# A change to a kernel

A Trainium2 kernel in raw Bass. Each change is traced through the code before it is run; then its result is given, and at the end why.

## The inputs

From the reference program:

~~~python
D_MODEL = 1024
BATCH = 1
SEQ = 128
DEPTH = 2
DEC_BATCH = 1
DEC_SEQ = 1024
PAST_LEN = 128
GRID_W = 64
EPS = 1e-6
N_BRANCH = 3
FN_WIDTH = D_MODEL // 4
FN_GROUPS = 4
POOL_WINDOWS = (2, 4, 8, 16)
POOL_WIDTH = D_MODEL // 4
POOL_GC = POOL_WIDTH // len(POOL_WINDOWS)
N_HEADS = 8
QK_NOPE = D_MODEL // 16
QK_ROPE = D_MODEL // 32
V_DIM = D_MODEL // 16
Q_RANK = D_MODEL // 4
KV_RANK = D_MODEL // 8
ATT_WIDTH = N_HEADS * V_DIM
ROPE_THETA = 10000.0
Q_BLOCK = 128
IN_SIZES = (FN_WIDTH, FN_WIDTH, POOL_WIDTH, POOL_WIDTH, Q_RANK, KV_RANK, QK_ROPE, ATT_WIDTH, N_BRANCH * D_MODEL)
IN_WIDTH = sum(IN_SIZES)
kernel_name = "hybrid_fourier_pool_mla_diffusion_step"
_drawn_inputs = setup_inputs
def setup_inputs(seed: int = 0) -> dict:
    key = jax.random.key(seed)
    ks = jax.random.split(key, 24)
    f32 = jnp.float32
    def nrm(k, shape, s):
        return jax.random.normal(k, shape, f32) * s
    return {
        'x_prompt': nrm(ks[0], (BATCH, SEQ, D_MODEL), 1.0),
        'x_sample': nrm(ks[1], (DEC_BATCH, DEC_SEQ, D_MODEL), 1.0),
        'cache_ckv': nrm(ks[2], (DEC_BATCH, DEPTH, PAST_LEN, KV_RANK), 1.0),
        'cache_krope': nrm(ks[3], (DEC_BATCH, DEPTH, PAST_LEN, QK_ROPE), 1.0),
        'c': nrm(ks[4], (DEC_BATCH, D_MODEL), 1.0),
        'c_ctx': nrm(ks[5], (D_MODEL,), 1.0),
        'norm_g': 1.0 + nrm(ks[6], (DEPTH, D_MODEL), 0.02),
        'w_mod': nrm(ks[7], (DEPTH, D_MODEL, 3 * D_MODEL), 0.5 * D_MODEL ** -0.5),
        'b_mod': nrm(ks[8], (DEPTH, 3 * D_MODEL), 0.01),
        'w_in': nrm(ks[9], (DEPTH, D_MODEL, IN_WIDTH), D_MODEL ** -0.5),
        'pool_w': nrm(ks[10], (DEPTH, len(POOL_WINDOWS), POOL_GC, POOL_GC), POOL_GC ** -0.5),
        'pool_scale': 1.0 + nrm(ks[11], (DEPTH, POOL_WIDTH), 0.02),
        'q_norm_g': 1.0 + nrm(ks[12], (DEPTH, Q_RANK), 0.02),
        'w_q_up': nrm(ks[13], (DEPTH, Q_RANK, N_HEADS * (QK_NOPE + QK_ROPE)), Q_RANK ** -0.5),
        'kv_norm_g': 1.0 + nrm(ks[14], (DEPTH, KV_RANK), 0.02),
        'w_kv_up': nrm(ks[15], (DEPTH, KV_RANK, N_HEADS * (QK_NOPE + V_DIM)), KV_RANK ** -0.5),
        'w_br_a': nrm(ks[16], (DEPTH, FN_WIDTH, D_MODEL), FN_WIDTH ** -0.5),
        'w_br_b': nrm(ks[17], (DEPTH, POOL_WIDTH, D_MODEL), POOL_WIDTH ** -0.5),
        'w_br_c': nrm(ks[18], (DEPTH, ATT_WIDTH, D_MODEL), ATT_WIDTH ** -0.5),
        'w_out': nrm(ks[19], (DEPTH, D_MODEL, D_MODEL), D_MODEL ** -0.5),
        'final_norm_g': 1.0 + nrm(ks[20], (D_MODEL,), 0.02),
    }
def setup_inputs(seed=0):
    import zlib
    import numpy as np
    out = dict(_drawn_inputs(seed))
    spreads = {}
    factors = {'cache_ckv': 8.0,
     'cache_krope': 8.0,
     'norm_g': 2.944,
     'b_mod': 3.979,
     'pool_scale': 8.0,
     'q_norm_g': 8.0,
     'w_q_up': 2.746,
     'kv_norm_g': 2.918,
     'final_norm_g': 2.947}
    for name, (base, spread) in spreads.items():
        noise = np.random.default_rng([zlib.crc32(name.encode()), seed]).standard_normal(out[name].shape)
        drawn = base * np.exp(spread * noise) if base else spread * noise
        out[name] = __import__('jax').numpy.asarray(drawn.astype(out[name].dtype))
    for name, factor in factors.items():
        out[name] = (out[name] * factor).astype(out[name].dtype)
    return out
~~~

## The kernel

This version passes the check below. Parts that the changes do not touch are left out, as marked.

~~~python
import numpy as np
from concourse import mybir
from concourse.alu_op_type import AluOpType as ALU
F32 = mybir.dt.float32
F32R = mybir.dt.float32r
ACT = mybir.ActivationFunctionType
AX = mybir.AxisListType
P = 128
D = 1024
DEPTH = 2
SEQ = 128
LAT = 1024
PAST = 128
TOK = LAT + SEQ
TT = TOK // P
KF = D // P
CH = 384
NCH = TOK // CH
CT = CH // P
HEADS = 8
NOPE, ROPE, VDIM = 64, 32, 64
QR, KVR = 256, 128
KEYS = LAT + PAST + SEQ
KS = KEYS // P
EPS = 1e-6
# ... lines 26 to 32 stand in the diff
SAMPLE0, PROMPT0, POOLW = PAD, PAD + LAT + 2 * PAD, LAT + SEQ + 4 * PAD
KVW = 224
def make_tables():
    n = np.arange(P)
    def cs(r, length, scale):
        ang = 2 * np.pi * ((n[:, None] * (8 * n[None, :] + r)) % length) / length if length == LAT \
# ... lines 39 to 61 left out
    half = ROPE // 2
    freqs = (10000.0 ** (-np.arange(0, half, 2, dtype=np.float32) / half)).astype(np.float32)
# ... lines 64 to 76 left out
    for g, w in enumerate(WINDOWS):
        rows = slice(64 * (g % 2), 64 * (g % 2) + 64)
        for e, (start, length) in enumerate(((0, LAT), (LAT - PAD, LAT), (0, SEQ), (SEQ - PAD, SEQ))):
# ... lines 80 to 85 left out
def bank_plan():
    phases = []
    def add(layer, name, first, banks, count):
        phases.append(((layer, name), first, banks, count))
    add(0, "vec", 6, 1, 1)
    add(0, "mod", 0, 6, 16)
# ... lines 92 to 98 stand in the diff
        add(l, "seq", 6, 2, 12)
        add(l, "chan", 0, 6, 6)
        add(l, "pool", 0, 6, 6)
        add(l, "attn", 6, 2, len(attention_items()))
        add(l, "score", 0, 5, HEADS * (3 * TT - 2))
        add(l, "mixed", 5, 1, HEADS * GROUPS)
# ... lines 105 to 131 left out
K_CHUNKS = ((0, 512), (512, 1024), (1024, 1280))
# ... lines 133 to 157 left out
VALUE_PARTS = ((0, 9), (9, 10))
# ... lines 159 to 178 left out
def attention_items():
# ... lines 180 to 184 left out
    return {key: n for n, key in enumerate(order)}
def hybrid_step(nc, x_prompt, x_sample, cache_ckv, cache_krope, c, c_ctx, norm_g, w_mod, b_mod, w_in,
# ... lines 187 to 190 left out
    class Region:
        def __init__(self, start, size):
            self.at, self.end = start, start + size
        def put(self, name, shape, dt=F32):
            t = nc.alloc_sbuf_tensor_at(name, [P] + shape, dt, offset=self.at)
            self.at += (4 * int(np.prod(shape)) + 31) // 32 * 32
            assert self.at <= self.end, name
            return t
# ... lines 199 to 205 stand in the diff
        return Region(*starts[name])
    const = Region(at, 229344 - at)
    ident = const.put("ident", [P])
    ones = const.put("ones", [P])
    q_scale = const.put("q_scale", [TOK])
    rope_at = const.at
    rope = const.put("rope", [2, 8, ROPE])
    rot_tmp = const.put("rot_tmp", [8, ROPE])
    r = Region(rope_at, 3072)
    rinvT = r.put("sum_inv_rows", [2, 2 * P])
    mixed_out = r.put("mixed_out", [2 * P])
    r = Region(rope_at, 3072)
# ... lines 218 to 226 left out
    ssq = const.put("ssq", [CT])
    root = const.put("root", [CT])
    rinv = const.put("rinv", [CT])
    lat_ssq = const.put("lat_ssq", [2 * TT])
# ... lines 231 to 235 left out
    rowsum = const.put("rowsum", [2])
    sum_inv = const.put("sum_inv", [2])
    qtmp_at = const.at
    qtmp = const.put("q_value", [2, CH])
    r = Region(qtmp_at, 1536)
    gq_rows = r.put("gq_rows", [QR])
# ... lines 242 to 247 stand in the diff
    XL = r.put("xn_low", [KF, TOK], F32R)
    r = region("xy")
    qhatT = r.put("qhatT", [2, TOK])
    V = r.put("values", [KS, HEADS * VDIM])
    kT = r.put("kT", [2, 2, KEYS], F32R)
    dft_at = r.at
    qT = r.put("qT", [2, 2, TOK], F32R)
    P0 = r.put("probs0", [TOK])
    r = Region(dft_at, starts["xy"][0] + SZ_XY - dft_at)
# ... lines 257 to 259 left out
    H = region("r2").put("rows", [TT, D])
    Y = region("r2").put("merged", [KF, TOK])
    r = region("r2")
    atok = r.put("fourier_in", [TT, 256])
    winA = Region(r.at, 4 * TT * QR).put("winA", [POOLW])
    qlat = r.put("qlat", [TT, QR])
    winB = Region(r.at, 4 * 9 * KVW).put("winB", [POOLW])
    kvk = r.put("kvk", [KS, KVW])
    binp = r.put("pool_in", [2, POOLW])
    r = region("r2")
    PT = r.put("probsT", [2, 2, 9, 2 * P], F32R)
    ws = region("ws").put("split_ws", [2, 2, KF, P], F32R)
    r = region("ws")
    dft_sd = r.put("dft_sd", [8, 256])
    U = r.put("dft_u", [8, 256])
    r = region("ws")
    P1 = r.put("probs1", [TOK])
    vh = r.put("head_values", [KS, 4, VDIM], F32R)
    PTp = r.put("probsT_prompt", [2, P], F32R)
    r = region("ws")
    gateB = r.put("gate_rows", [2, D])
    finalB = r.put("final_rows", [D])
    tmpw = r.put("tmpw", [2, 256])
    r = region("s")
    wq_raw = r.put("wq_raw", [2, HEADS * (NOPE + ROPE)])
    wkv = r.put("wkv", [HEADS * P])
    ckvT = r.put("ckvT", [KEYS])
    wq = r.put("wq_head", [2, 2, P])
    r = region("s")
    xhat = r.put("xhat", [CT, D])
    vtmp = r.put("xn_value", [3, CH])
    r = region("s")
# ... lines 292 to 294 left out
    diag = Region(qtmp_at, 4 * 2 * CH).put("diag", [4, P])
    r = region("ws")
    vec_rows = r.put("vec_rows", [P])
    mod_flat = r.put("mod_flat", [16, P])
    PS = nc.alloc_psum_tensor("ps", [P, 8, 512], F32)
    sems = {}
    def S(name):
        if name not in sems:
            sems[name] = nc.alloc_semaphore(name)
        return sems[name]
    bank_full = [S(f"bank_full{b}") for b in range(8)]
    bank_free = [S(f"bank_free{b}") for b in range(8)]
    raw_in = [S(f"raw_in{s}") for s in range(4)]
    SMALL = 16 * 13
    attn = attention_items()
    def item(l, phase, n):
        first, banks, start = plan[(l, phase)]
        return first + n % banks, start[n % banks] + n // banks
    def pe_takes(pe, l, phase, n):
        b, use = item(l, phase, n)
# ... lines 315 to 317 left out
    def filled(eng, l, phase, n):
        b, use = item(l, phase, n)
        eng.wait_ge(bank_full[b], use + 1)
        return b
    def read_out(eng, l, phase, n):
        b, use = item(l, phase, n)
        eng.wait_ge(bank_free[b], use + 1)
    units = []
    unit_at = {}
    def unit(key, srcs, split, release):
        unit_at[key] = len(units)
        units.append((srcs, split, release))
    n_split = 0
    split_plan = []
    last_in = {}
    def split_unit(key, srcs, dest, release):
        nonlocal n_split
        unit(key, srcs, n_split, None)
# ... lines 336 to 352 stand in the diff
            for n in (later(u) if l == 0 else ()):
                lm, m = LATER[n]
                unit(("later", n), [(0, KF, wcols(w_mod, lm, m * P))], None, (16 * (n + 1),))
# ... lines 356 to 368 stand in the diff
        h, j = divmod(m, TT)
        if j == 8:
            return PTp[:, part:part + 1, :]
        return PT[:, (j // 2) % 2, part, 3 * gg:3 * gg + 3, (j % 2) * P:(j % 2) * P + P]
    def pair_values(pair, k0, k1):
        return V[:, k0:k1, pair * P:(pair + 1) * P].rearrange("p k (h v) -> p k h v", h=2)
# ... lines 375 to 377 left out
    def arrived(eng, n):
        eng.wait_ge(raw_in[n % 4], arrived_at[n])
    def load_units(sp, lo, hi):
        for n in range(lo, hi):
            srcs = units[n][0]
            if n >= 4:
                _, k, release = units[n - 4]
                if k is not None:
                    sp.wait_ge(S("split_low"), k + 1)
                elif len(release) == 1:
                    sp.wait_ge(S("mod_sum"), release[0])
# ... lines 389 to 395 stand in the diff
    def rows_arrived(eng, ch, times):
        eng.wait_ge(S(f"rows_in{ch}"), 16 * CT * times)
    def low_done(eng, n):
        eng.wait_ge(S("xn_low_even"), (n + 1) // 2)
        if n // 2:
# ... lines 401 to 410 left out
    def _(sp):
        sp.dma_start(ident[:], tab["ident"]).then_inc(S("ident_in"), 16)
        for row, src in ((0, b_mod[0].rearrange("(r p) -> r p", p=P)), (24, b_mod[1].rearrange("(r p) -> r p", p=P)),
# ... lines 414 to 417 left out
            sp.dma_start(vec_rows[row:row + src.shape[0], :], src).then_inc(S("vec_in"), 16)
        xs = x_sample[0].rearrange("(t p) d -> p t d", p=P)
        def load_rows(t):
            sp.dma_start(H[:, t, :], xs[:, t, :] if t < 8 else x_prompt[0]).then_inc(S(f"rows_in{t // CT}"), 16)
        load_units(sp, 0, 6)
        for t in range(CT):
            load_rows(t)
            load_units(sp, 6 + 3 * t, 9 + 3 * t)
        load_units(sp, 15, unit_at[("tok", 0, 2)])
        for dst, src in ((q_scale, "q_scale"), (edge, "edge"), (pool_mat, "vec_zero")):
            sp.dma_start(dst[:], tab[src]).then_inc(S("const_in"), 16)
        for t in range(CT, 2 * CT):
            load_rows(t)
        load_units(sp, unit_at[("tok", 0, 2)], unit_at[("tok", 0, 4)])
        for t in range(2 * CT, TT):
            load_rows(t)
        for l in range(DEPTH):
            for ch in range(NCH):
                low_done(sp, KF * ((l * NCH) + ch + 1))
                sl = slice(ch * CH, (ch + 1) * CH)
                sp.dma_start(park_hi[:, :, sl], XH[:, :, sl].bitcast(F32)).then_inc(S("parked"), 16)
                sp.dma_start(park_lo[:, :, sl], XL[:, :, sl].bitcast(F32)).then_inc(S("parked"), 16)
                if ch == 0:
                    load_units(sp, unit_at[("tok", l, 4)], unit_at[("tok", l, 5)] + 1)
            sp.dma_start(gq_rows[:], q_norm_g[l:l + 1, :].broadcast_to([P, QR])).then_inc(S("small_in"), 16)
            sp.dma_start(gkv_rows[:], kv_norm_g[l:l + 1, :].broadcast_to([P, KVR])).then_inc(S("small_in"), 16)
# ... lines 444 to 446 left out
            sp.dma_start(kvk[:, 8, 0:KVR], cache_ckv[0, l]).then_inc(S("small_in"), 16)
            for off in (128, 160, 192):
                sp.dma_start(kvk[:, 8, off:off + ROPE], cache_krope[0, l]).then_inc(S("small_in"), 16)
# ... lines 450 to 456 left out
            load_units(sp, unit_at[("feat", l, 0)], unit_at[("feat", l, 9)] + 1)
            sp.wait_ge(S("lat_ready"), l + 1)
            sp.dma_start(new_ckv[0, l], kvk[:, 9, 0:KVR]).then_inc(S("stored"), 16)
            sp.dma_start(new_krope[0, l], kvk[:, 9, KVR:KVR + ROPE]).then_inc(S("stored"), 16)
            sp.wait_ge(S("parked"), 16 * 6 * (l + 1))
            filled(sp, l, "feat", 29)
# ... lines 463 to 468 left out
            def back(full, parked, k0, k1, name, ch=None):
                sl = slice(0, TOK) if ch is None else slice(ch * CH, (ch + 1) * CH)
                sp.dma_start(full[:, k0:k1, sl].bitcast(F32), parked[:, k0:k1, sl]).then_inc(S(name), 16)
            filled(sp, l, "score", (HEADS - 1) * (3 * TT - 2) - 1)
            sp.wait_ge(S("v_ready"), HEADS * (l + 1))
            back(XH, park_hi, 0, KF, "xn_back")
            back(XL, park_lo, 3, 4, "xn_back")
            filled(sp, l, "score", HEADS * (3 * TT - 2) - 1)
            back(XL, park_lo, 0, 3, "xn_back")
            back(XL, park_lo, 4, 6, "xn_back")
            filled(sp, l, "attn", attn[("t", TILES - 2, 2)])
            for ch in range(NCH):
                back(XL, park_lo, 6, KF, f"xn_back{ch}", ch)
# ... lines 482 to 489 left out
            for t in range(TT):
                if l == 0:
                    src = xs[:, t, :] if t < 8 else x_prompt[0]
                else:
                    src = rows_mid[:, t, :]
                sp.dma_start(H[:, t, :], src).then_inc(S(f"rows_in{t // CT}"), 16)
            if l + 1 == DEPTH:
                sp.dma_start(finalB[:], final_norm_g.rearrange("(a d) -> a d", a=1).broadcast_to([P, D])).then_inc(S("final_in"), 16)
            hi = unit_at[("tok", l + 1, 3)] + 1 if l + 1 < DEPTH else len(units)
            load_units(sp, unit_at[("out", l, 4)], hi)
            if l + 1 < DEPTH:
                for t in range(TT):
                    sp.wait_ge(S("rows_added"), 4 * TT * l + 3 * TT + t + 1)
                    sp.dma_start(rows_mid[:, t, :], H[:, t, :]).then_inc(S(f"mid_out{t // CT}"), 16)
# ... lines 504 to 510 left out
    @block.scalar
    def _(act):
        a = nc.scalar
        def split_high(key):
            k = split_k[key]
            n, dest, free_after = split_plan[k]
# ... lines 517 to 523 stand in the diff
                if l == 0:
                    rows_arrived(act, ch, 1)
                else:
                    act.wait_ge(S("rows_added"), 4 * TT * (l - 1) + 3 * TT + t + 1)
                a.activation(xhat[:, tt, :], H[:, t, :], ACT.Square, accum_out=ssq[:, tt:tt + 1])\
                    .then_inc(S("squares"), 1)
        def norm_roots(l, ch):
            if ch:
                filled(act, l, "norm", ch * KF - 1)
            squares(l, ch)
            act.wait_ge(S("mean_sq"), l * NCH + ch + 1)
            a.activation(root[:], ssq[:], ACT.Sqrt).then_inc(S("roots"), 1)
        def norm_values(l, ch, f0, f1):
            for f in range(f0, f1):
# ... lines 538 to 544 left out
                for i, (cond, c0, c1) in enumerate(parts):
                    ins = a.activation(vtmp[:, n % 3, c0:c1], PS[:, b, c0:c1], ACT.Identity,
# ... lines 547 to 549 left out
        read_out(act, 0, "vec", 0)
        for cond in range(2):
            a.activation(silu_c[:, :, cond], vecT[:, 68 + 8 * cond:76 + 8 * cond], ACT.Silu).then_inc(S("silu_c"), 1)
        norm_roots(0, 0)
        split_high(("tok", 0, 0))
        norm_values(0, 0, 0, 4)
        split_high(("tok", 0, 1))
# ... lines 557 to 592 stand in the diff
                    a.activation(lat_root[:], lat_ssq[:], ACT.Sqrt).then_inc(S("lat_root"), 1)
                if 1 <= u < 9:
                    split_high(("feat", l, u + 1))
                for ch in range(NCH):
                    b = filled(act, l, "feat", 3 * u + ch)
                    if u < 2:
                        if ch == 0:
                            act.wait_ge(S("pads"), l + 1)
                        for cond, c0, c1 in cond_parts(ch):
                            o = SAMPLE0 + ch * CH if cond == 0 else PROMPT0 - c0
                            ins = a.activation(binp[:, u, o + c0:o + c1], PS[:, b, c0:c1], ACT.Copy)
# ... lines 604 to 608 left out
            for n in range(6):
                b = filled(act, l, "turn", n)
                kt, ch = n // 3, n % 3
                a.activation(qhatT[:, kt, ch * CH:(ch + 1) * CH], PS[:, b, 0:CH], ACT.Copy).then_inc(bank_free[b], 1)
            for s in range(KS):
                b = filled(act, l, "val", s)
                a.activation(V[:, s, :], PS[:, b, :], ACT.Copy).then_inc(bank_free[b], 1)
            for n in range(12):
                b = filled(act, l, "seq", n)
                a.activation(XR[:, n % 2, :, n // 2, :], PS[:, b, 0:256].rearrange("p (c m) -> p c m", c=2),
                             ACT.Copy).then_inc(bank_free[b], 1)
# ... lines 620 to 630 left out
            def turned_high(m, gg):
# ... lines 632 to 642 left out
                ins = a.activation(turned_place(m, gg, 0), PS[:, b, 0:n * P].rearrange("p (k c) -> p k c", k=n), ACT.Copy)
                if gg == n - 1:
# ... lines 645 to 649 left out
                    ins = a.activation(sums_place(m), PS[:, b, CH:CH + P], ACT.Copy)
                ins.then_inc(S("pt_high"), 1)
            def lift(hh, gr):
# ... lines 653 to 659 left out
                a.activation(mixed_out[rows, 0:w], PS[lows, b, 0:w], ACT.Copy).then_inc(S("lifted"), 1)
            def beside_high(kind, h, i):
                if kind == "q":
                    sl = slice(i * CH, (i + 1) * CH)
                    read_out(act, l, "attn", attn[(kind, h, i)])
                    if h >= 2 and i == 0:
                        filled(act, l, "score", (h - 1) * (3 * TT - 2) - 1)
                    a.activation(qT[:, h % 2, 0, sl], qtmp[:, i % 2, :], ACT.Copy).then_inc(S("q_high"), 1)
                elif kind == "k":
                    b = filled(act, l, "attn", attn[(kind, h, i)])
                    c0, c1 = K_CHUNKS[i]
                    a.activation(kT[0:NOPE, h % 2, 0, c0:c1], PS[0:NOPE, b, 0:c1 - c0], ACT.Copy)\
                        .then_inc(S("k_high"), 1)
            def values_high(pair, part):
                k0, k1 = VALUE_PARTS[part]
                if pair:
                    filled(act, l, "mixed", 2 * pair * GROUPS - 2 + part)
                else:
                    for n in (KS - 2, KS - 1):
                        read_out(act, l, "val", n)
                    filled(act, l, "seq", 11)
                a.activation(vh[:, k0:k1, 0:4:3, :], pair_values(pair, k0, k1), ACT.Copy).then_inc(S("v_high"), 1)
# ... lines 682 to 704 left out
            split_high(("gate", l, 0))
            split_high(("gate", l, 1))
            def y_high(ch, j):
# ... lines 708 to 712 left out
                a.activation(XH[:, j, sl], Y[:, j, sl], ACT.Copy).then_inc(S("y_high"), 1)
            for n in range(24):
                for ch in range(NCH):
                    b = filled(act, l, "gate", 3 * n + ch)
                    if 3 * n + ch >= 3:
                        read_out(act, l, "branch", 3 * n + ch - 3)
                    a.activation(sig[:, ch, :], PS[:, b, 0:CH], ACT.Sigmoid).then_inc(bank_free[b], 1)
                    if n == 23:
                        if ch == 0:
                            filled(act, l, "branch", 68)
                            split_high(("out", l, 0))
                            split_high(("out", l, 1))
                        for j in range(KF - 1):
                            y_high(ch, j)
                if n + 2 < 24:
                    split_high(("gate", l, n + 2))
# ... lines 729 to 731 left out
            for u in (2, 3):
                split_high(("out", l, u))
            for u in range(4, 8):
                split_high(("out", l, u))
            if l + 1 < DEPTH:
                split_high(("tok", l + 1, 0))
                split_high(("tok", l + 1, 1))
                norm_roots(l + 1, 0)
                norm_values(l + 1, 0, 0, KF)
            else:
                for ch in range(NCH):
                    act.wait_ge(S("roots"), DEPTH * NCH + ch)
                    squares(DEPTH, ch)
                    act.wait_ge(S("mean_sq"), DEPTH * NCH + ch + 1)
                    a.activation(root[:], ssq[:], ACT.Sqrt).then_inc(S("roots"), 1)
    @block.gpsimd
    def _(pool):
        g = nc.gpsimd
        def split_low(key):
            k = split_k[key]
# ... lines 752 to 758 stand in the diff
                pool.wait_ge(S("xn_high"), n + 1)
                sl = slice(ch * CH, (ch + 1) * CH)
                g.tensor_tensor(XL[:, f, sl], vtmp[:, (ch * KF + f) % 3, :], XH[:, f, sl].bitcast(F32),
                                ALU.subtract).then_inc(S("xn_low_even"), 1)
        g.memset(ones[:], 1.0).then_inc(S("ones"), 1)
        split_low(("tok", 0, 0))
        norm_low(0, 0, 0, 4)
        split_low(("tok", 0, 1))
# ... lines 767 to 775 stand in the diff
            for i, (o, w) in enumerate(((0, PAD), (SAMPLE0 + LAT, 2 * PAD), (PROMPT0 + SEQ, PAD))):
                ins = g.memset(binp[:, :, o:o + w], 0.0)
            ins.then_inc(S("pads"), 1)
            for u in range(2, 10):
                split_low(("feat", l, u))
            filled(pool, l, "turn", 13)
            for kt in range(2):
                read_out(pool, l, "feat", 3 * kt + 2)
# ... lines 784 to 803 left out
            def values_low(pair, part):
# ... lines 805 to 807 left out
                k0, k1 = VALUE_PARTS[part]
                g.tensor_tensor(vh[:, k0:k1, 1:3, :], pair_values(pair, k0, k1), vh[:, k0:k1, 0:4:3, :].bitcast(F32),
                                ALU.subtract).then_inc(S("v_ready"), 1)
            def q_low(h, i):
# ... lines 812 to 815 left out
                g.tensor_tensor(qT[:, h % 2, 1, sl], qtmp[:, i % 2, :], qT[:, h % 2, 0, sl].bitcast(F32), ALU.subtract)\
                    .then_inc(S("q_low"), 1)
            def gated(hh, gr):
# ... lines 819 to 827 left out
                g.tensor_tensor(x, sums, x, ALU.mult).then_inc(S("scaled"), 1)
                pool.wait_ge(S("scaled"), l * HEADS * GROUPS + G + 1)
                read_out(pool, l, "mixed", G)
                g.tensor_tensor(x, mixed_out[rows, 0:w], x, ALU.mult).then_inc(S("gated"), 1)
            read_out(pool, l, "feat", 29)
# ... lines 833 to 847 left out
            split_low(("gate", l, 0))
            split_low(("gate", l, 1))
            for j in range(KF):
                for b in range(3):
                    if 3 * j + b == 23:
                        split_low(("out", l, 0))
                        split_low(("out", l, 1))
                        for ch in range(NCH):
                            for jj in range(0, KF, 2):
                                sl = slice(ch * CH, (ch + 1) * CH)
                                pool.wait_ge(S("y_high"), l * NCH * KF + Y_PIECES.index((ch, jj)) + 1)
                                g.tensor_tensor(XL[:, jj, sl], Y[:, jj, sl], XH[:, jj, sl].bitcast(F32), ALU.subtract)\
                                    .then_inc(S("y_low_even"), 1)
                    if b:
                        for ch in range(NCH):
                            q = 6 * j + (b - 1) * 3 + ch
                            sl = slice(ch * CH, (ch + 1) * CH)
                            read_out(pool, l, "branch", (3 * j + b) * 3 + ch)
                            if b == 1:
                                read_out(pool, l, "branch", 3 * j * 3 + ch)
# ... lines 868 to 874 left out
            for u in (2, 3):
                split_low(("out", l, u))
            for p in range(4):
                for t in range(TT):
                    n = p * TT + t
                    if l + 1 < DEPTH and p == 3 and t in (1, 2):
                        split_low(("tok", l + 1, t - 1))
                    if t == 5 and p in (0, 1):
                        split_low(("out", l, 4 + 2 * p))
                        split_low(("out", l, 5 + 2 * p))
                    read_out(pool, l, "out", n)
                    if p == 0:
                        rows_arrived(pool, t // CT, l + 2)
                    dst = H[:, t, p * 256:(p + 1) * 256]
                    g.tensor_tensor(dst, dst, tmpw[:, n % 2, :], ALU.add).then_inc(S("rows_added"), 1)
                    if l + 1 < DEPTH and p == 3 and t in NORM_IN_OUT:
                        norm_low(l + 1, *NORM_IN_OUT[t])
    @block.vector
    def _(dve):
        v = nc.vector
        def norm_scale(l, ch, final=False):
            gch = l * NCH + ch
            dve.wait_ge(S("squares"), CT * (gch + 1))
            v.tensor_scalar(ssq[:], ssq[:], 1.0 / D, EPS, ALU.mult, ALU.add).then_inc(S("mean_sq"), 1)
# ... lines 899 to 903 left out
            for tt in range(CT):
                t = ch * CT + tt
                if final:
                    v.scalar_tensor_tensor(H[:, t, :], H[:, t, :], rinv[:, tt:tt + 1], finalB[:], ALU.mult,
                                           ALU.mult).then_inc(S("y_rows"), 1)
                else:
                    v.tensor_scalar(xhat[:, tt, :], H[:, t, :], rinv[:, tt:tt + 1], None, ALU.mult)\
                        .then_inc(S("xhat"), 1)
        def norm_dve(l, ch, f0=0, f1=KF):
            for f in range(f0, f1):
                n = ch * KF + f
                read_out(dve, l, "norm", n)
                if l and f == 0:
                    filled(dve, l - 1, "out", 3 * TT + ch * CT + CT - 1)
                sl = slice(ch * CH, (ch + 1) * CH)
                v.tensor_copy(XH[:, f, sl], vtmp[:, n % 3, :]).then_inc(S("xn_high"), 1)
                if f % 2:
                    dve.wait_ge(S("xn_high"), l * NCH * KF + n + 1)
                    v.tensor_tensor(XL[:, f, sl], vtmp[:, n % 3, :], XH[:, f, sl].bitcast(F32), ALU.subtract)\
                        .then_inc(S("xn_low_odd"), 1)
        def later_modulation(n):
# ... lines 925 to 930 left out
            read_out(dve, 0, *later_item(n))
            v.tensor_tensor(modT[:, l % 2, m, :], mod_pair[:], vecT[:, 24 * l + m:24 * l + m + 1].broadcast_to([P, 2]),
                            ALU.add).then_inc(S("mod_ready"), 1)
        def mod_products(n):
            nu = unit_at[("later", n)]
            arrived(dve, nu)
            for k in range(KF):
                for cond in range(2):
                    acc = mod_sums[:, n % 2, cond, :]
                    w = raw[:, nu % 4, k, :]
                    if k == 0:
                        v.tensor_scalar(acc, w, silu_c[:, k, cond:cond + 1], None, ALU.mult).then_inc(S("mod_sum"), 1)
                    else:
                        dve.wait_ge(S("mod_sum"), 16 * n + 2 * k + cond - 1)
                        v.scalar_tensor_tensor(acc, w, silu_c[:, k, cond:cond + 1], acc, ALU.mult, ALU.add)\
                            .then_inc(S("mod_sum"), 1)
        def scales(l):
            for cond in range(2):
                ins = v.scalar_tensor_tensor(scaleT[:, :, cond], modT[:, l % 2, 8:16, cond], 1.0,
                                             vecT[:, 48 + 8 * l:56 + 8 * l], ALU.add, ALU.mult)
# ... lines 951 to 953 left out
        read_out(dve, 0, "vec", 0)
# ... lines 955 to 962 left out
        read_out(dve, 0, "modt", 0)
        scales(0)
        norm_dve(0, 0)
        for l in range(DEPTH):
            for ch in (1, 2):
                norm_scale(l, ch)
                norm_dve(l, ch)
            dve.wait_ge(S("small_in"), SMALL * (l + 1))
# ... lines 971 to 987 stand in the diff
            kr = kvk[:, 0:8, KVR:KVR + ROPE]
            kr1 = kvk[:, 0:8, KVR + ROPE:KVR + 2 * ROPE]
            for hf in range(2):
                for a2 in range(2):
                    o = 16 * a2 + 8 * hf
                    oo = 16 * a2 + 8 * (1 - hf)
                    v.tensor_tensor(rot_tmp[:, :, o:o + 8], kr[:, :, oo:oo + 8], rope[:, 1, :, o:o + 8], ALU.mult)\
                        .then_inc(S("rope_rot"), 1)
            v.tensor_tensor(kr1, kr, rope[:, 0], ALU.mult).then_inc(S("rope_rot"), 1)
            dve.wait_ge(S("rope_rot"), 6 * l + 5)
            v.tensor_tensor(kr1, kr1, rot_tmp[:], ALU.add).then_inc(S("rope_rot"), 1)
            dve.wait_ge(S("rope_rot"), 6 * l + 6)
            v.tensor_copy(kvk[:, 0:8, KVR + 2 * ROPE:KVW], kr1)
            for o in (160, 192):
                v.tensor_copy(kvk[:, 9, o:o + ROPE], kvk[:, 9, KVR:KVR + ROPE])
# ... lines 1003 to 1005 left out
            for t in range(TT):
                v.scalar_tensor_tensor(qlat[:, t, :], qlat[:, t, :], lat_rinv[:, t:t + 1], gq_rows[:], ALU.mult, ALU.mult)
            for t in range(TT):
                s = t if t < 8 else 9
                ins = v.scalar_tensor_tensor(kvk[:, s, 0:KVR], kvk[:, s, 0:KVR], lat_rinv[:, TT + t:TT + t + 1],
                                             gkv_rows[:], ALU.mult, ALU.mult)
            ins.then_inc(S("lat_ready"), 1)
            filled(dve, l, "feat", 29)
# ... lines 1014 to 1019 left out
            half = 0.5 ** 0.5
            v.tensor_tensor(ss, atok[:, 0:4, :], atok[:, 4:8, :], ALU.add).then_inc(S("dft8"), 1)
            v.tensor_tensor(dd, atok[:, 0:4, :], atok[:, 4:8, :], ALU.subtract).then_inc(S("dft8"), 1)
            dve.wait_ge(S("dft8"), 8 * l + 2)
            v.tensor_tensor(atok[:, 0:2, :], ss[:, 0:2], ss[:, 2:4], ALU.add).then_inc(S("dft8"), 1)
            v.tensor_tensor(U[:, 4], ss[:, 0], ss[:, 2], ALU.subtract)
            v.tensor_tensor(U[:, 5], ss[:, 3], ss[:, 1], ALU.subtract)
            v.tensor_tensor(atok[:, 2], dd[:, 1], dd[:, 3], ALU.subtract).then_inc(S("dft8"), 1)
# ... lines 1028 to 1030 left out
            v.tensor_tensor(U[:, 1], atok[:, 0], atok[:, 1], ALU.subtract)
            v.scalar_tensor_tensor(U[:, 2], atok[:, 2], half, dd[:, 0], ALU.mult, ALU.add)
            v.scalar_tensor_tensor(U[:, 6], atok[:, 2], -half, dd[:, 0], ALU.mult, ALU.add).then_inc(S("dft8"), 1)
            v.scalar_tensor_tensor(U[:, 3], atok[:, 3], -half, dd[:, 2], ALU.mult, ALU.subtract).then_inc(S("dft8"), 1)
            v.scalar_tensor_tensor(U[:, 7], atok[:, 3], -half, dd[:, 2], ALU.mult, ALU.add).then_inc(S("dft8"), 1)
            for n in range(4):
# ... lines 1037 to 1042 left out
                for u in range(2):
                    ins = v.tensor_tensor(kT[NOPE:, u, 1, sl], PS[NOPE:, b, 0:w], kT[NOPE:, u, 0, sl].bitcast(F32),
                                          ALU.subtract)
                ins.then_inc(bank_free[b], 1)
            def head_weights(h):
# ... lines 1048 to 1050 left out
                c0 = h * (NOPE + ROPE)
                v.tensor_copy(wq[:, u, :, 0:96], wq_raw[:, :, c0:c0 + 96])
                for a2 in range(2):
                    for hf in range(2):
                        dst = wq[:, u, :, 96 + 16 * a2 + 8 * hf:104 + 16 * a2 + 8 * hf]
                        so = c0 + NOPE + 16 * a2 + 8 * (1 - hf)
                        ins = v.tensor_scalar(dst, wq_raw[:, :, so:so + 8], 1.0 if hf else -1.0, None, ALU.mult)
                ins.then_inc(S("wq_ready"), 1)
            def beside_dve(kind, h, i):
                b = filled(dve, l, "attn", attn[(kind, h, i)])
                if kind == "q":
# ... lines 1062 to 1065 left out
                    v.tensor_tensor(qtmp[:, i % 2, :], PS[:, b, 0:CH], q_scale[:, sl], ALU.mult).then_inc(bank_free[b], 1)
                elif kind == "k":
                    c0, c1 = K_CHUNKS[i]
                    dve.wait_ge(S("k_high"), (l * HEADS + h) * 3 + i + 1)
                    v.tensor_tensor(kT[0:NOPE, h % 2, 1, c0:c1], PS[0:NOPE, b, 0:c1 - c0],
                                    kT[0:NOPE, h % 2, 0, c0:c1].bitcast(F32), ALU.subtract).then_inc(bank_free[b], 1)
            def pool_edges(kt):
                dve.wait_ge(S("window"), 6 * l + (2 if kt == 0 else 6))
                for hf, wn in ((0, winA), (1, winB)):
                    rows = slice(64 * hf, 64 * hf + 64)
                    for e, o in enumerate((SAMPLE0, SAMPLE0 + LAT - PAD, PROMPT0, PROMPT0 + SEQ - PAD)):
                        ins = v.tensor_tensor(wn[rows, o:o + PAD], wn[rows, o:o + PAD], edge[rows, kt, e, :], ALU.mult)
                    ins.then_inc(S("edges"), 1)
                dve.wait_ge(S("edges"), 4 * l + 2 * kt + 2)
                for hf, wn in ((0, winA), (1, winB)):
                    rows = slice(64 * hf, 64 * hf + 64)
                    x = binp[rows, kt, PAD:POOLW - PAD]
                    v.scalar_tensor_tensor(x, wn[rows, PAD:POOLW - PAD], 1.0 / WINDOWS[2 * kt + hf], x, ALU.mult,
                                           ALU.subtract).then_inc(S("pooled"), 1)
# ... lines 1085 to 1124 left out
            def turned_low(m, gg):
# ... lines 1126 to 1128 left out
                v.tensor_tensor(turned_place(m, gg, 1), PS[:, b, 0:n * P].rearrange("p (k c) -> p k c", k=n),
                                turned_place(m, gg, 0).bitcast(F32), ALU.subtract).then_inc(bank_free[b], 1)
# ... lines 1131 to 1183 left out
            for j in range(KF):
                for b3 in range(3):
# ... lines 1186 to 1201 left out
                    for ch in range(NCH):
                        n = u * 3 + ch
                        read_out(dve, l, "gate", n)
# ... lines 1205 to 1213 left out
                        v.tensor_tensor(dst, PS[:, b, 0:CH], sig[:, ch, :], ALU.mult).then_inc(bank_free[b], 1)
# ... lines 1215 to 1222 left out
            for n in range(4):
                read_out(dve, l, "gbc", n)
            for p in range(4):
                for t in range(TT):
                    n = p * TT + t
                    b = filled(dve, l, "out", n)
                    if n >= 2:
                        dve.wait_ge(S("rows_added"), 4 * TT * l + n - 1)
                    v.tensor_tensor(tmpw[:, n % 2, :], PS[:, b, 0:256], gateB[:, int(t == 8), p * 256:(p + 1) * 256],
                                    ALU.mult).then_inc(bank_free[b], 1)
# ... lines 1233 to 1247 left out
    def _(pe):
        mm = nc.tensor.matmul
        def three_pass(out, wh, wl, xh, xl, first, last):
            mm(out, wh, xh, start=first, stop=False)
            mm(out, wh, xl, start=False, stop=False)
            return mm(out, wl, xh, start=False, stop=last)
        def mod_item(m):
# ... lines 1255 to 1257 left out
            for k in range(KF):
                ins = mm(PS[0:2, b, 0:P], silu_c[:, k, :], raw[:, nu % 4, k, :], start=(k == 0), stop=(k == KF - 1))
# ... lines 1260 to 1266 left out
        def norm_turn(l, ch, f0, f1):
            if f0 == 0:
                pe.wait_ge(S("xhat"), 9 * l + CT * (ch + 1))
            for f in range(f0, f1):
                b = pe_takes(pe, l, "norm", ch * KF + f)
                for tt in range(CT):
                    ins = nc.tensor.transpose(PS[:, b, tt * P:(tt + 1) * P], xhat[:, tt, f * P:(f + 1) * P], ident[:])
# ... lines 1274 to 1279 left out
        for m in range(16):
            mod_item(m)
        for m in range(10, 16):
            read_out(pe, 0, "mod", m)
        for m in range(16):
            ins = nc.tensor.transpose(PS[:, 6, 2 * m:2 * m + 2], mod_flat[0:2, m, :], ident[0:2, 0:2])
# ... lines 1286 to 1311 stand in the diff
                pe.wait_ge(S("split_low"), split_k[("feat", l, u)] + 1)
                for ch in range(NCH):
                    columns("feat", l, u, ch, 3 * u + ch)
            pe.wait_ge(S("lat_ready"), l + 1)
            for n in range(6):
                kt, ch = n // 3, n % 3
                b = pe_takes(pe, l, "turn", n)
                for tt in range(CT):
                    ins = nc.tensor.transpose(PS[:, b, tt * P:(tt + 1) * P], qlat[:, ch * CT + tt, kt * P:(kt + 1) * P], ident[:])
                ins.then_inc(bank_full[b], 1)
            for kind in range(2):
                for n in range(4):
                    b = pe_takes(pe, l, "turn", 6 + 4 * kind + n)
                    for s in range(3 * n, min(3 * n + 3, KS)):
                        src = kvk[:, s, 0:P] if kind == 0 else kvk[:, s, KVW - P:KVW]
                        ins = nc.tensor.transpose(PS[:, b, (s - 3 * n) * P:(s - 3 * n + 1) * P], src, ident[:])
                    ins.then_inc(bank_full[b], 1)
            for n in range(4):
                read_out(pe, l, "turn", 6 + n)
# ... lines 1331 to 1336 left out
            for n in range(12):
# ... lines 1338 to 1343 left out
                elif r == 5:
# ... lines 1345 to 1349 left out
            for n in range(10, 12):
                read_out(pe, l, "seq", n)
            cd, sd, nsd = chan_dft[:, 0, :], chan_dft[:, 1, :], chan_dft[:, 2, :]
            for n in range(6):
# ... lines 1354 to 1358 left out
                elif part == 1:
# ... lines 1360 to 1367 left out
            def beside_pe(kind, h, i):
# ... lines 1369 to 1376 left out
                else:
                    c0, c1 = K_CHUNKS[i]
                    ins = mm(PS[0:NOPE, b, 0:c1 - c0], wkv[:, h * P:h * P + NOPE], ckvT[:, c0:c1], start=True, stop=True)
                ins.then_inc(bank_full[b], 1)
            def scores(m, c):
                h, j = divmod(m, TT)
                if j == 0 and c == 0:
                    pe.wait_ge(S("q_low"), (l * HEADS + h + 1) * 3)
                    for i in range(3):
                        read_out(pe, l, "attn", attn[("k", h, i)])
# ... lines 1387 to 1390 left out
                three_pass(PS[:, b, 0:P if j == 8 else CH], qT[:, u, 0, qs], qT[:, u, 1, qs], kT[:, u, 0, ks],
                           kT[:, u, 1, ks], True, True).then_inc(bank_full[b], 1)
            def turn(m, gg):
                read_out(pe, l, "score", score_item(m, gg))
# ... lines 1395 to 1455 left out
            for j in range(KF):
                for b3 in range(3):
                    u = 3 * j + b3
                    pe.wait_ge(S("split_low"), split_k[("gate", l, u)] + 1)
# ... lines 1460 to 1472 left out
                    k0, k1 = ((0, 2), (2, 4), (4, 8))[b3]
# ... lines 1474 to 1481 left out
            for p in range(4):
                pe.wait_ge(S("split_low"), split_k[("out", l, 2 * p + 1)] + 1)
# ... lines 1484 to 1524 left out
~~~

## The check

Each version is built for the chip and then run in the instruction-level simulator with its race detector on. The run must end, and the outputs must be finite and agree with the reference within bounds. A version can fail by a data race, a semaphore race, a deadlock, NaN or inf, wrong values, a read of memory that it has not written, or a refusal by the build. The simulator fills memory that was never written with NaN and refuses most reads of bytes that still belong to an earlier tile.

## Change 1, to the kernel above

~~~diff
--- before.py
+++ after.py
@@ -26,7 +26,8 @@
 GRID_W = 64
 WINDOWS = (2, 4, 8, 16)
 COL_AIN, COL_AZ, COL_BIN, COL_BZ, COL_Q, COL_KV, COL_CZ, COL_G = 0, 256, 512, 768, 1024, 1280, 1440, 1952
-TOK_COLS = (COL_AIN, COL_Q, COL_CZ - 256)
+LATENT = QR + KVR + 32
+TOK_UNITS = tuple((COL_AIN + P * i, P) for i in range(2)) + tuple((COL_Q + P * i, min(P, LATENT - P * i)) for i in range(4))
 FEAT_COLS = tuple(COL_BIN + P * i for i in range(2)) + tuple(COL_AZ + P * i for i in range(2)) \
     + tuple(COL_BZ + P * i for i in range(2)) + tuple(COL_CZ + P * i for i in range(4))
 PAD = 8
@@ -92,7 +93,7 @@
     add(0, "modt", 6, 1, 1)
     add(0, "norm", 6, 2, NCH * KF)
     for l in range(DEPTH):
-        add(l, "tok", 0, 3, 3 * TT)
+        add(l, "tok", 0, 3, 2 * TT)
         add(l, "feat", 0, 6, 3 * len(FEAT_COLS))
         add(l, "turn", 0, 6, 14)
         add(l, "val", 6, 2, KS)
@@ -199,7 +200,7 @@
     SZ_BR, SZ_RAW, SZ_XY, SZ_R2, SZ_WS, SZ_S = 36864, 16384, 73728, 36864, 16384, 17408
     at = base
     starts = {}
-    for name, size in (("br", SZ_BR), ("raw", SZ_RAW), ("xy", SZ_XY), ("r2", SZ_R2), ("ws", SZ_WS), ("s", SZ_S)):
+    for name, size in (("br", SZ_BR), ("ws", SZ_WS), ("raw", SZ_RAW), ("xy", SZ_XY), ("r2", SZ_R2), ("s", SZ_S)):
         starts[name] = (at, size)
         at += size
     def region(name):
@@ -242,6 +243,7 @@
     gkv_rows = r.put("gkv_rows", [KVR])
     BR = region("br").put("branch", [KF, TOK])
     bs = region("br").put("split_br", [4, 2, KF, P], F32R)
+    wlat = Region(starts["br"][0] + 4 * 2 * 2 * KF * P, SZ_BR + SZ_WS).put("split_latent", [2, KF, LATENT], F32R)
     raw = region("raw").put("raw", [4, KF, P])
     r = region("xy")
     XH = r.put("xn_high", [KF, TOK], F32R)
@@ -336,17 +338,17 @@
         split_plan.append((unit_at[key], dest, last_in.get(dest)))
         last_in[dest] = release
         n_split += 1
-    def wcols(w, l, c0):
-        return w[l].rearrange("(k p) n -> p k n", p=P)[:, :, c0:c0 + P]
+    def wcols(w, l, c0, width=P):
+        return w[l].rearrange("(k p) n -> p k n", p=P)[:, :, c0:c0 + width]
     for m in range(16):
         unit(("mod", 0, m), [(0, KF, wcols(w_mod, 0, m * P))], None, (0, "mod", m))
     for l in range(DEPTH):
-        for p in range(3):
-            for u in range(2):
-                split_unit(("tok", l, 2 * p + u), [(0, KF, wcols(w_in, l, TOK_COLS[p] + u * P))],
-                           2 + 2 * (p % 2) + u, (l, "tok", p * TT + TT - 1))
+        for u, (c0, width) in enumerate(TOK_UNITS):
+            split_unit(("tok", l, u), [(0, KF, wcols(w_in, l, c0, width))], 2 + u if u < 2 else 4 + u,
+                       (l, "tok", (TT if u < 2 else 2 * TT) - 1))
+        last_in[0] = (l, "tok", 2 * TT - 1)
         for u, c0 in enumerate(FEAT_COLS):
-            split_unit(("feat", l, u), [(0, KF, wcols(w_in, l, c0))], u % 2, (l, "feat", 3 * u + 2))
+            split_unit(("feat", l, u), [(0, KF, wcols(w_in, l, c0))], 2 + u if u < 2 else u % 2, (l, "feat", 3 * u + 2))
         for u in range(3 * KF):
             split_unit(("gate", l, u), [(0, KF, wcols(w_in, l, COL_G + (u % 3) * D + (u // 3) * P))],
                        u % 2, (l, "gate", 3 * u + 2))
@@ -356,13 +358,19 @@
         for u in range(8):
             split_unit(("out", l, u), [(0, KF, wcols(w_out, l, u * P))], 2 + u % 4,
                        (l, "out", (u // 2) * TT + TT - 1))
+        for d in range(6, 10):
+            last_in[d] = (l, "out", 4 * TT - 1)
     arrivals = [0] * 4
     arrived_at = []
     for n, (srcs, _, _) in enumerate(units):
         arrivals[n % 4] += 16 * len(srcs)
         arrived_at.append(arrivals[n % 4])
     def split_dest(d):
+        if d >= 6:
+            return wlat[:, :, :, P * (d - 6):min(P * (d - 5), LATENT)]
         return ws[:, d] if d < 2 else bs[:, d - 2]
+    def raw_unit(n):
+        return raw[:, n % 4, :, 0:units[n][0][0][2].shape[-1]]
     split_no = {u: k for k, (u, _, _) in enumerate(split_plan)}
     split_k = {key: split_no[n] for key, n in unit_at.items() if n in split_no}
     def turned_place(m, gg, part):
@@ -389,7 +397,7 @@
                 else:
                     filled(sp, *release)
             for k0, k1, src in srcs:
-                sp.dma_start(raw[:, n % 4, k0:k1, :], src).then_inc(raw_in[n % 4], 16)
+                sp.dma_start(raw_unit(n)[:, k0:k1, :], src).then_inc(raw_in[n % 4], 16)
     def load_branch(sp, l, j):
         for k0, k1, src in ((0, 2, w_br_a), (2, 4, w_br_b), (4, 8, w_br_c)):
             sp.dma_start(wbr[:, j % 2, k0:k1, :], wcols(src, l, j * P)).then_inc(S(f"branch_in{j % 2}"), 16)
@@ -517,7 +525,7 @@
             arrived(act, n)
             if free_after:
                 filled(act, *free_after)
-            a.activation(split_dest(dest)[:, 0], raw[:, n % 4], ACT.Copy).then_inc(S("split_high"), 1)
+            a.activation(split_dest(dest)[:, 0], raw_unit(n), ACT.Copy).then_inc(S("split_high"), 1)
         def squares(l, ch):
             for tt in range(CT):
                 t = ch * CT + tt
@@ -557,36 +565,33 @@
         norm_values(0, 0, 4, KF)
         for l in range(DEPTH):
             norm_roots(l, 1)
-            for p in range(3):
+            for p in range(2):
                 for t in range(TT):
                     b = filled(act, l, "tok", p * TT + t)
                     if t == 0:
-                        act.wait_ge(S("xhat"), 9 * l + 3 * (p + 1))
+                        act.wait_ge(S("xhat"), 9 * l + (9 if p else 3))
                         if l:
-                            act.wait_ge(S(f"mid_out{p}"), 16 * CT)
+                            for ch in ((1, 2) if p else (0,)):
+                                act.wait_ge(S(f"mid_out{ch}"), 16 * CT)
                     if p == 0:
                         ins = a.activation(atok[:, t, :], PS[:, b, 0:256], ACT.Copy)
-                    elif p == 1:
-                        ins = a.activation(qlat[:, t, :], PS[:, b, 0:256], ACT.Copy)
                     else:
                         s = t if t < 8 else 9
-                        ins = a.activation(kvk[:, s, 0:160], PS[:, b, 96:256], ACT.Copy)
+                        a.activation(qlat[:, t, :], PS[:, b, 0:QR], ACT.Copy)
+                        ins = a.activation(kvk[:, s, 0:LATENT - QR], PS[:, b, QR:LATENT], ACT.Copy)
                     ins.then_inc(bank_free[b], 1)
                     if p == 0 and t + 1 in NORM_IN_ROWS:
                         norm_values(l, NORM_IN_ROWS[t + 1], 0, KF)
                     if p == 0 and t == 2:
                         norm_roots(l, 2)
-                    if p == 0 and t == 5:
-                        for u in (2, 3):
+                    if p == 0 and t in (2, 5):
+                        for u in ((2, 3) if t == 2 else (4, 5)):
                             split_high(("tok", l, u))
-                    if p == 1 and t == 0:
-                        for u in (4, 5):
-                            split_high(("tok", l, u))
-                if p == 1:
-                    if l:
-                        act.wait_ge(S("rows_added"), 4 * TT * l)
+                if p == 0:
                     split_high(("feat", l, 0))
                     split_high(("feat", l, 1))
+            if l:
+                act.wait_ge(S("rows_added"), 4 * TT * l)
             for u in range(10):
                 if u == 1:
                     act.wait_ge(S("lat_mean"), l + 1)
@@ -752,7 +757,7 @@
             n, dest, _ = split_plan[k]
             pool.wait_ge(S("split_high"), k + 1)
             d = split_dest(dest)
-            g.tensor_tensor(d[:, 1], raw[:, n % 4], d[:, 0].bitcast(F32), ALU.subtract).then_inc(S("split_low"), 1)
+            g.tensor_tensor(d[:, 1], raw_unit(n), d[:, 0].bitcast(F32), ALU.subtract).then_inc(S("split_low"), 1)
         def norm_low(l, ch, f0=0, f1=KF):
             for f in range(f0 + f0 % 2, f1, 2):
                 n = l * NCH * KF + ch * KF + f
@@ -767,9 +772,8 @@
         norm_low(0, 0, 4, KF)
         for l in range(DEPTH):
             for u in range(2, 6):
-                if u == 2:
-                    norm_low(l, 1)
-                    norm_low(l, 2)
+                if u % 2 == 0:
+                    norm_low(l, u // 2)
                 split_low(("tok", l, u))
             split_low(("feat", l, 0))
             split_low(("feat", l, 1))
@@ -971,17 +975,15 @@
             if l == 0:
                 dve.wait_ge(S("const_in"), 48)
             for t in range(TT):
+                s = t if t < 8 else 9
                 read_out(dve, l, "tok", TT + t)
-                v.tensor_tensor_reduce(rot_tmp[:].rearrange("p a b -> p (a b)"), qlat[:, t, :], qlat[:, t, :], 1.0, 0.0, ALU.mult, ALU.add,
+                squares = rot_tmp[:].rearrange("p a b -> p (a b)")
+                v.tensor_tensor_reduce(squares, qlat[:, t, :], qlat[:, t, :], 1.0, 0.0, ALU.mult, ALU.add,
                                        lat_ssq[:, t:t + 1]).then_inc(S("lat_ssq"), 1)
-                dve.wait_ge(S("lat_ssq"), 18 * l + t + 1)
-            for t in range(TT):
-                s = t if t < 8 else 9
-                read_out(dve, l, "tok", 2 * TT + t)
-                v.tensor_tensor_reduce(rot_tmp[:].rearrange("p a b -> p (a b)")[:, 0:KVR], kvk[:, s, 0:KVR],
-                                       kvk[:, s, 0:KVR], 1.0, 0.0, ALU.mult, ALU.add,
-                                       lat_ssq[:, TT + t:TT + t + 1]).then_inc(S("lat_ssq"), 1)
-                dve.wait_ge(S("lat_ssq"), 18 * l + TT + t + 1)
+                dve.wait_ge(S("lat_ssq"), 18 * l + 2 * t + 1)
+                v.tensor_tensor_reduce(squares[:, 0:KVR], kvk[:, s, 0:KVR], kvk[:, s, 0:KVR], 1.0, 0.0, ALU.mult,
+                                       ALU.add, lat_ssq[:, TT + t:TT + t + 1]).then_inc(S("lat_ssq"), 1)
+                dve.wait_ge(S("lat_ssq"), 18 * l + 2 * t + 2)
             v.tensor_scalar(lat_ssq[:, 0:TT], lat_ssq[:, 0:TT], 1.0 / QR, EPS, ALU.mult, ALU.add)
             v.tensor_scalar(lat_ssq[:, TT:2 * TT], lat_ssq[:, TT:2 * TT], 1.0 / KVR, EPS, ALU.mult, ALU.add)\
                 .then_inc(S("lat_mean"), 1)
@@ -1286,26 +1288,26 @@
         ins.then_inc(bank_full[6], 1)
         norm_turn(0, 0, 0, KF)
         for l in range(DEPTH):
-            for p in range(3):
-                pe.wait_ge(S("split_low"), split_k[("tok", l, 2 * p + 1)] + 1)
-                w = bs[:, 2 * (p % 2):2 * (p % 2) + 2]
+            for p in range(2):
+                pe.wait_ge(S("split_low"), split_k[("tok", l, 5 if p else 1)] + 1)
                 for t in range(TT):
                     if p == 0 and t % CT == 0:
                         low_done(pe, KF * (l * NCH + t // CT + 1))
                     b = pe_takes(pe, l, "tok", p * TT + t)
                     sl = slice(t * P, (t + 1) * P)
-                    out = PS[:, b, 0:256]
+                    out = PS[:, b, 0:LATENT if p else 256]
                     for k in range(KF):
+                        wh, wl = (wlat[:, i, k, :] if p else bs[:, 0:2, i, k, :] for i in range(2))
                         if p == 0 and t in NORM_IN_ROWS:
                             norm_turn(l, NORM_IN_ROWS[t], k, k + 1)
-                        ins = three_pass(out, XH[:, k, sl], XL[:, k, sl], w[:, :, 0, k, :], w[:, :, 1, k, :],
-                                         k == 0, k == KF - 1)
+                        ins = three_pass(out, XH[:, k, sl], XL[:, k, sl], wh, wl, k == 0, k == KF - 1)
                     ins.then_inc(bank_full[b], 1)
             def columns(phase, l, u, ch, n):
                 b = pe_takes(pe, l, phase, n)
                 sl = slice(ch * CH, (ch + 1) * CH)
+                weights = split_dest(split_plan[split_k[(phase, l, u)]][1])
                 for k in range(KF):
-                    ins = three_pass(PS[:, b, 0:CH], ws[:, u % 2, 0, k, :], ws[:, u % 2, 1, k, :], XH[:, k, sl],
+                    ins = three_pass(PS[:, b, 0:CH], weights[:, 0, k, :], weights[:, 1, k, :], XH[:, k, sl],
                                      XL[:, k, sl], k == 0, k == KF - 1)
                 ins.then_inc(bank_full[b], 1)
             for u in range(10):
~~~

### Trace

1. Hunks in order.
- Constants: `LATENT` = 256+128+32 = 416. `TOK_UNITS` has two units at 0 and 128, then 1024, 1152, 1280 (width 128) and 1408 (width 32).
- Bank plan: "tok" falls from 27 to 18 items in banks 0..2.
- Layout: "ws" now follows "br", and `wlat` [2,8,416] starts at br+16384.
- Units: tok dests become 2,3,6,7,8,9, feat 0 and 1 go to 2,3, and new `last_in` entries appear for 0 and 6..9.
- `split_dest` and `raw_unit` change shape by width, used in load, high split and low split.
- ACT: two tok passes, splits moved to t=2, t=5 and the end of p=0, and the `rows_added` wait moved after tok.
- Pool: `norm_low(l,2)` moves behind tok 2 and 3.
- DVE: one loop of 18 `lat_ssq` increments.
- PE: two passes, and `columns` takes its weights from the split plan.

2. Bytes. `bs` slots are 2*8*128*4 = 8192. Dests 2,3 are br 0..16384, and dests 4,5 are 16384..32768. `wlat` is 2*8*416*4 = 26624, so it covers br 16384..43008. SZ_BR is 36864, so the tail of 6144 bytes lies in ws, inside ws slot 0. The high part is br 16384..29696 and stays in br. The low part is 29696..43008, so only Pool's writes reach ws. The region sum is unchanged, since only the order changes.

3. Does the ws tail hit `vec_rows` and `mod_flat` in layer 0? Those are ws 0..512 and 512..8704. Pool writes the tail in `split_low(("tok",0,2))` and later, after `norm_low(l, u // 2)` = `norm_low(0,1)`, which waits `xn_high` >= 9 and up. DVE issues those copies after `read_out(dve, 0, "modt", 0)`, hence after PE's transposes out of `mod_flat`. That wait orders the pair.

4. Does the tail hit `gateB` in layer 1? `gateB` row 0 is ws 0..4096, and out item 34 (p=3, t=7) reads its bytes 3072..4096. ACT's free_after for dests 6..9 is only `filled` of out 35, which says nothing about DVE's read. The removed early `rows_added` wait makes this suspicious. The writer, though, is Pool, whose stream first passes `read_out(pool, l, "out", n)` for n up to 35, and DVE increments `bank_free` on the very read of `gateB`. ACT's high part does not touch ws. `tmpw` at ws 12288 lies outside the tail. The order holds through Pool's own stream.

5. `wlat` against out weights of the previous layer: out 6,7 sit in dests 4,5, read by PE until item 35. `last_in[d] = (l, "out", 4 * TT - 1)` covers it. Tok(1,0) and tok(1,1) in dests 2,3 wait for out 26, the release of out 4,5.

6. Feat weights. Feat 0,1 at dests 2,3 take free_after (l,"tok",8), PE's last read of `bs[:, 0:2]`. Feat 2 takes dest 0 with free_after (l,"tok",17), after which `wlat` is dead. Feat 3 takes dest 1, where ws bytes from 12288 held `tmpw`; ACT's moved `rows_added` >= 36 in layer 1 precedes the u loop and hence `split_high(("feat", l, 2))` at u=1. If feat u=2 outputs go into `BR` (those lines are left out), they follow full of item 6, which PE issues after feat 0,1; MATMULs complete in order, as the Trainium skill's TensorE page states.

7. `columns`: for gate, dest is u%2, the same as before; for feat the plan gives 2,3,0,1,... PE waits `split_low` of the same unit. The shape [P,2,KF,128] indexed `[:, 0, k, :]` is right.

8. Split order. Plan order is tok 0..5, feat 0..9. ACT issues tok 2,3 at t=2, 4,5 at t=5, then feat 0,1. Pool issues 2,3,4,5, feat 0,1. The counts k+1 match.

9. Can ACT and Pool lock? Pool now needs split_high 2,3 before `norm_low(l,2)`. ACT issues them at t=2 right after `norm_roots(l,2)`, while values for chunk 2 must come later than those roots. Values for chunk 1 have to be finished by then, since `norm_roots(l,2)` waits norm item 15, and Pool serves chunk 1 before tok 2. PE needs `low_done` 24 at t=6, so chunk 2's values come at t of about 3 or 4, ahead of split 4,5 at t=5; Pool's order agrees. The `NORM_IN_ROWS` values are left out but unchanged.

10. Loads. Tok 4,5 reuse the raw slots of tok 0,1 and are loaded after chunk 0 parks. Feat 0 and 1 need split_low of tok 2,3, then the SP stream through the parks of chunk 2 (`norm_low(l,2)`) and the small loads. ACT now asks for feat 0 before draining tok p=1. No printed SP wait before that load depends on tok p=1; lines 444-446 and 450-456 are left out.

11. Raw widths: tok 5 loads `raw[:, 1, :, 0:32]` (unit 21), copies 32 columns, and subtracts the same 32 into `wlat[..., 384:416]`. No NaN columns are touched; the four parts cover 0..416.

12. PE p=1: out is 416 fp32 = 1664 bytes, below the 2 KiB bank. Moving is `wlat[:, i, k, :]` in F32R, guarded by split_low of tok 5. For p=0, `bs[:, 0:2, i, k, :]` equals the old slices. 18 items leave six uses in each of three banks.

13. ACT p=1 copies 0:256 to `qlat` and 256:416 to `kvk[..., 0:160]`, with the increment on the second. ACT is strict FIFO, as the Trainium skill's PSUM page says, and the second copy closes the bank. `qlat` and `kvk` lie on H bytes 9216..27392, rows 2 to 6. Waits are `xhat` 9l+9 and `mid_out1`, `mid_out2`, with `mid_out0` from p=0. Both old passes' waits are kept.

14. Pool's pads on H rows 6..8 follow `norm_low(l,2)` and feat 0,1 splits. The old ACT stream also had no `mid_out2` wait before those splits, so that order comes through SP's arrival of feat 0, whose position in SP's stream is unchanged.

15. DVE: item TT+t covers both tensors. Counts run 1,2 at t=0, 9,10 at t=4, 17,18 at t=8, plus 18l. Each reduce into `rot_tmp` is waited before the next. `squares` is a local name in the DVE block and shadows nothing called there.

16. Weighing: no printed line gives a fault. The riskiest access is Pool's low write of `wlat` over `gateB` in layer 1, closed by `read_out(pool, l, "out", n)`. The remaining risk is a left-out SP wait that the earlier demand for feat 0 could turn into a cycle. The forecast is a pass.

Verdict before the run: it passes the check (chance of passing: 85 in 100).

### Result

The version passed the check. It also gave the right result on a Trainium2 chip.

## Why change 1 passed

A near version read memory that it had not written, or went out of bounds:

~~~text
RuntimeError: Attempt to read data for sbuf tensor split_ws_102 (id: 59) accessed memory that's potentially conflicting with
  - split_latent_81 (line 196, 
~~~

From that version to this one:

~~~diff
--- before.py
+++ after.py
@@ -244,7 +244,5 @@
     BR = region("br").put("branch", [KF, TOK])
     bs = region("br").put("split_br", [4, 2, KF, P], F32R)
-    half = starts["br"][0] + 4 * 2 * 2 * KF * P
-    wlat = Region(half, SZ_BR + SZ_WS).put("split_latent", [2, KF, LATENT], F32R)
-    wlat_end = half + 4 * 2 * KF * LATENT
+    wlat = Region(starts["br"][0] + 4 * 2 * 2 * KF * P, SZ_BR + SZ_WS).put("split_latent", [2, KF, LATENT], F32R)
     raw = region("raw").put("raw", [4, KF, P])
     r = region("xy")
@@ -281,7 +279,7 @@
     vh = r.put("head_values", [KS, 4, VDIM], F32R)
     PTp = r.put("probsT_prompt", [2, P], F32R)
-    finalB = region("ws").put("final_rows", [D])
-    r = Region(wlat_end, starts["ws"][0] + SZ_WS - wlat_end)
+    r = region("ws")
     gateB = r.put("gate_rows", [2, D])
+    finalB = r.put("final_rows", [D])
     tmpw = r.put("tmpw", [2, 256])
     r = region("s")
@@ -1308,6 +1306,7 @@
                 b = pe_takes(pe, l, phase, n)
                 sl = slice(ch * CH, (ch + 1) * CH)
+                weights = split_dest(split_plan[split_k[(phase, l, u)]][1])
                 for k in range(KF):
-                    ins = three_pass(PS[:, b, 0:CH], ws[:, u % 2, 0, k, :], ws[:, u % 2, 1, k, :], XH[:, k, sl],
+                    ins = three_pass(PS[:, b, 0:CH], weights[:, 0, k, :], weights[:, 1, k, :], XH[:, k, sl],
                                      XL[:, k, sl], k == 0, k == KF - 1)
                 ins.then_inc(bank_full[b], 1)
~~~

The change moves `("feat", l, 0)` and `("feat", l, 1)` to dests 2 and 3, in `bs`. It also lets the low part of `wlat` run 6144 bytes into ws slot 0. The reader on PE had to follow both moves. The line that keeps it right is `weights = split_dest(split_plan[split_k[(phase, l, u)]][1])`: the matmul takes its weights from the dest that the splits wrote, and its `split_low` wait names the same unit.

The near version kept `ws[:, u % 2, 0, k, :]` in `columns`. For feat 0 that is `ws` slot 0, whose first 6144 bytes had last been written through `split_latent`. Its message says that a read of `split_ws` met memory conflicting with `split_latent`. The likely reader is the first feat matmul; the message does not name the instruction. The rule comes from the message and the check: the simulator refuses most reads of bytes that are not made under the tensor that last wrote them. Had the read gone through, it would have multiplied by other weights (not run).

Placing `gateB` over the `wlat` tail is a second risk. Pool closes it with `read_out(pool, l, "out", n)`, since DVE frees each out bank on the very instruction that reads `gateB`.

The trace in hindsight. The forecast was right. Step 7, with the dests listed in step 6, decided it: the plan gives feat dests 2, 3, 0, 1, and `columns` takes the same ones. That is exactly where the near version broke, though step 16 ranked the `gateB` overlay as riskier. The tail of 6144 bytes, `gateB` bytes 3072..4096 at item 34, and the counts 9, 10 and 17, 18 all recount. Step 9's "t of about 3 or 4" is an inference, since `NORM_IN_ROWS` is left out: the roots at t=2 bound it from below and `low_done` before t=6 on PE bounds it from above. Steps 6, 10 and 14 lean on left-out lines, and step 13 infers completion order from a FIFO queue. The clean run finds no deadlock from the earlier demand for feat 0 and no race reported at the pads.

To carry over. When a change moves a staged weight tile to another slot, check that every reader's index follows the new destination. Check too which tensor last wrote the bytes of the old slot.
